# A change to a kernel

A Trainium2 kernel in raw Bass. Each change is traced through the code before it is run; then its result is given, and at the end why.

## The inputs

From the reference program:

~~~python
D_MODEL = 1024
BATCH = 1
SEQ = 256
DEPTH = 1
D_MIX = D_MODEL
ATT_HEADS = 8
HEAD_DIM = 64
D_ATT = ATT_HEADS * HEAD_DIM
CONV_GROUPS = 8
D_CONV = D_MIX - D_ATT
CONV_WIDTH = 31
Q_BLOCK = 128
N_EXPERTS = 32
TOP_K = 4
D_FF = 1024
SWIGLU_LIMIT = 7.0
SWIGLU_ALPHA = 1.702
RMS_EPS = 1e-6
LN_EPS = 1e-5
MASK_VALUE = -1e30
D_IN = 3 * D_ATT + ATT_HEADS + 2 * D_CONV
kernel_name = "hybrid_fox_conformer_moe_layer"
_drawn_inputs = setup_inputs
def setup_inputs(seed: int = 0) -> dict:
    key = jax.random.key(seed)
    ks = jax.random.split(key, 20)
    f32 = jnp.float32
    nrm = lambda k, shape, s: jax.random.normal(k, shape, f32) * s
    return {
        "x": nrm(ks[0], (BATCH, SEQ, D_MODEL), 1.0),
        "norm_mix_g": 1.0 + nrm(ks[1], (D_MODEL,), 0.02),
        "w_in": nrm(ks[2], (D_MODEL, D_IN), D_MODEL ** -0.5),
        "b_f": jax.random.uniform(ks[3], (ATT_HEADS,), f32, 1.0, 5.0),
        "b_glu": nrm(ks[4], (2 * D_CONV,), 0.02),
        "w_dw": nrm(ks[5], (CONV_WIDTH, D_CONV), CONV_WIDTH ** -0.5),
        "b_dw": nrm(ks[6], (D_CONV,), 0.02),
        "ln_g": 1.0 + nrm(ks[7], (D_CONV,), 0.02),
        "ln_b": nrm(ks[8], (D_CONV,), 0.02),
        "w_out": nrm(ks[9], (D_MIX, D_MODEL), D_MIX ** -0.5),
        "norm_ffn_g": 1.0 + nrm(ks[10], (D_MODEL,), 0.02),
        "w_router": nrm(ks[11], (D_MODEL, N_EXPERTS), D_MODEL ** -0.5),
        "b_router": nrm(ks[12], (N_EXPERTS,), 0.01),
        "w_gu": nrm(ks[13], (N_EXPERTS, D_MODEL, 2 * D_FF), D_MODEL ** -0.5),
        "b_gu": nrm(ks[14], (N_EXPERTS, 2 * D_FF), 0.02),
        "w_down": nrm(ks[15], (N_EXPERTS, D_FF, D_MODEL), D_FF ** -0.5),
        "b_down": nrm(ks[16], (N_EXPERTS, D_MODEL), 0.02),
        "norm_final_g": 1.0 + nrm(ks[17], (D_MODEL,), 0.02),
    }
def setup_inputs(seed=0):
    import zlib
    import numpy as np
    out = dict(_drawn_inputs(seed))
    spreads = {}
    factors = {'b_gu': 5.555, 'b_down': 6.379, 'norm_final_g': 2.869}
    for name, (base, spread) in spreads.items():
        noise = np.random.default_rng([zlib.crc32(name.encode()), seed]).standard_normal(out[name].shape)
        drawn = base * np.exp(spread * noise) if base else spread * noise
        out[name] = __import__('jax').numpy.asarray(drawn.astype(out[name].dtype))
    for name, factor in factors.items():
        out[name] = (out[name] * factor).astype(out[name].dtype)
    return out
~~~

## The kernel

This version passes the check below. Parts that the changes do not touch are left out, as marked.

~~~python
from contextlib import ExitStack
import concourse.bass as bass
import numpy as np
from concourse import mybir
F32 = mybir.dt.float32
BF16 = mybir.dt.bfloat16
I32 = mybir.dt.int32
U32 = mybir.dt.uint32
ALU = mybir.AluOpType
ACT = mybir.ActivationFunctionType
AX = mybir.AxisListType
P = 128
TOP_K = 4
Q_BLOCK = 128
SWIGLU_LIMIT = 7.0
SWIGLU_ALPHA = 1.702
RMS_EPS = 1e-6
LN_EPS = 1e-5
MASK_VALUE = -1e30
SENTINEL = 3e38
SLOTS = 11
SLOT = 4096
UNIT = 2048
BLOCK = 512
CAP = 64
def hybrid_layer(nc, x, norm_mix_g, w_in, b_f, b_glu, w_dw, b_dw, ln_g, ln_b, w_out, norm_ffn_g,
                 w_router, b_router, w_gu, b_gu, w_down, b_down, norm_final_g, out):
    _, SEQ, D = x.shape
    HEADS = b_f.shape[0]
    D_CONV = b_dw.shape[0]
    D_ATT = D - D_CONV
    DH = D_ATT // HEADS
    TAPS = w_dw.shape[0]
    E = w_router.shape[1]
    D_FF = w_down.shape[1]
    TB = SEQ // P
    KB = D // P
    CB = D_CONV // P
    FB = D_FF // P
    HALF = D // 2
    PAD = TAPS - 1
    SCALE = float(DH) ** -0.5
    assert SEQ == 2 * P == 2 * Q_BLOCK and D == D_FF == 1024 and D_ATT == D_CONV == HALF == 512
    assert DH == 64 and SEQ % CAP == 0 and E <= P
    PIECES = ["glu_a", "glu_g", "q", "k", "v", "out_conv", "out_att"]
    PIECE_COLS = {"q": 0, "k": D_ATT, "v": 2 * D_ATT,
                  "glu_a": 3 * D_ATT + HEADS, "glu_g": 3 * D_ATT + HEADS + D_CONV}
    F_COL = 3 * D_ATT
    PIECE_SLOT = {"glu_a": 2, "glu_g": 3, "q": 4, "k": 5, "v": 6, "out_conv": 9, "out_att": 10}
    UP_CHUNKS, DOWN_CHUNKS = KB // 2, FB // 4
    CHUNKS = UP_CHUNKS + DOWN_CHUNKS
    PAIRS = E // 2
    assert E % 2 == 0
    def slot_of(e, i):
        return (CHUNKS * e + i) % SLOTS
    def uses_of(e, i):
        number = CHUNKS * e + i
        return number // SLOTS + 1 + int(number >= SLOTS and number % SLOTS == 0)
    GROUPS = [(0, [0, 1, 2, 3]), (0, [4, 5, 6, 7])] + [(1, [h, h + 1]) for h in range(0, HEADS, 2)]
    with ExitStack() as ctx:
        def sb(name, shape, dt):
            return ctx.enter_context(nc.sbuf_tensor(name, shape, dt))
        def sem(name):
            return ctx.enter_context(nc.semaphore(name))
        ring = sb("ring", [P, SLOTS * SLOT], F32)
        main = sb("main", [P, 16 * BLOCK + SEQ], F32)
        def blocks(first, n=1):
            return main[:, first * BLOCK:(first + n) * BLOCK]
        def unit(n):
            return ring[:, n * UNIT:(n + 1) * UNIT]
# ... lines 71 to 86 left out
        ROWS_SLOT, CONV_SLOT, KEYS_SLOT = 1, 7, 8
# ... lines 88 to 105 left out
        GAIN_SLOT = (CHUNKS * E + CHUNKS) % SLOTS
        final_gain = ring[:, GAIN_SLOT * SLOT:GAIN_SLOT * SLOT + D]
        bgu_rows = sb("bgu_rows", [P, HALF], F32)
        extra_sel = sb("extra_sel", [P, 2, 2, CAP], F32)
        ident = sb("ident", [P, P], F32)
        ident_b = sb("ident_b", [P, P], BF16)
        causal = sb("causal", [P, P], BF16)
# ... lines 113 to 118 left out
        G_MIX, B_A, B_G, B_DW, LN_G, LN_B, G_FFN = 0, 8, 12, 16, 20, 24, 28
# ... lines 120 to 137 left out
        over_all = sb("over_all", [1, 1], I32)
        select = sb("select", [P, TB, CAP], BF16)
        weighted = sb("weighted", [P, TB, 2 * CAP], F32)
        resid = ctx.enter_context(nc.psum_tensor("resid", [P, TB, D], F32))
        work = ctx.enter_context(nc.psum_tensor("work", [P, 4, 512], F32))
        GATE_BANK, UP_BANK, TURN_BANK, OUT_BANK = range(4)
        S_BANKS, T_BANK, O_BANK = (2, 1), 3, 0
        x_in = [sem(f"x_in{t}") for t in range(TB)]
        vecs_in, dw_in, wf_in, bf_in = sem("vecs_in"), sem("dw_in"), sem("wf_in"), sem("bf_in")
        bgu_in, router_in, final_gain_in = sem("bgu_in"), sem("router_in"), sem("final_gain_in")
        bdown_in, decay_in, result_out = sem("bdown_in"), sem("decay_in"), sem("result_out")
        glu_in = [{name: sem(f"{name}_in{half}") for name in PIECES[:2]} for half in range(2)]
# ... lines 150 to 166 left out
        logits_done = sem("logits_done")
        top_step, top_diff, top_exp, gates_ready = sem("top_step"), sem("top_diff"), sem("top_exp"), sem("gates_ready")
        sentinels_ready, logits_scaled, largest_ready, lowest_masked = sem("sentinels_ready"), sem("logits_scaled"), sem("largest_ready"), sem("lowest_masked")
# ... lines 170 to 177 left out
        FIRST = 2
        OPS = TAPS - FIRST + 2
        BANK_OF = {n: (n - 1) % 4 for n in range(1, 10)} | {10: 1, 11: 3}
        MEAN_BANK, VAR_BANK = 2, 0
        HALVES = 2 * TB
        HT_BANKS = ((1, 2), (0, 1))
        LOGITS_BANKS = (3, 2)
        def piece(name):
            return slot_of_piece(name).rearrange("p (k n) -> p k n", k=4 if name.startswith("out") else KB)
        def chunk(s):
            return ring[:, s * SLOT:(s + 1) * SLOT]
        def slot_of_piece(name):
            return chunk(PIECE_SLOT[name])
        def probs(g):
            return (early_probs if g < 2 else late_probs)[:, g % 2, :]
        def experts_over(eng):
            eng.wait_ge(over_ready, 1)
            return eng.value_load(over_all[0:1, 0:1], min_val=0, max_val=E)
        def extras(eng, one, total):
            with eng.If(total > 0):
                with eng.Fori(0, E) as e:
                    more = eng.value_load(over[0:1, 0, bass.ds(e, 1)], min_val=0, max_val=1)
                    before = eng.value_load(over[0:1, 1, bass.ds(e, 1)], min_val=0, max_val=E)
                    with eng.If(more > 0):
                        with eng.Fori(0, SEQ // CAP - 1) as r:
                            one(e, r + 1, before * (SEQ // CAP - 1) + r)
        block = ctx.enter_context(nc.Block())
        @block.sync
        def _(sp):
# ... lines 207 to 219 left out
            for name in PIECES[2:]:
# ... lines 221 to 227 left out
                if name == "q":
                    sp.dma_start(bgu_rows[:, :], b_gu.rearrange("e (r n) -> (e r) n", n=HALF)).then_inc(bgu_in, 16)
            released = {ROWS_SLOT: ((vecs_turned, 1),),
                        PIECE_SLOT["glu_a"]: ((proj_done, 5),), PIECE_SLOT["glu_g"]: ((proj_done, 5),), PIECE_SLOT["q"]: ((proj_done, 7),),
# ... lines 232 to 235 left out
            def load_chunk(e, i, s):
                if i < UP_CHUNKS:
                    src = w_gu[e, 2 * P * i:2 * P * (i + 1), :].rearrange("(p b) n -> p (b n)", b=2)
                else:
                    f = 4 * P * (i - UP_CHUNKS)
                    src = w_down[e, f:f + 4 * P, :].rearrange("(p b) n -> p (b n)", b=4)
                sp.dma_start(chunk(s), src).then_inc(slot_full[s], 16)
            def load_first_reused(e, i):
                f = 4 * P * (i - UP_CHUNKS)
                src = w_down[e, f:f + 4 * P, :].rearrange("(p b) n -> p b n", b=4)
                for half, (used, count_) in enumerate(((first_unit_used, 1), (slots_used, 1))):
                    sp.wait_ge(used, count_)
                    to = unit(half).rearrange("p (b n) -> p b n", b=2)
                    sp.dma_start(to, src[:, 2 * half:2 * half + 2, :]).then_inc(slot_full[0], 16)
# ... lines 250 to 264 left out
            def extra(e, r, o):
                sp.wait_ge(slots_used, o * CHUNKS + CHUNKS * E)
                for i in range(CHUNKS):
                    load_chunk(e, i, slot_of(E, i))
# ... lines 269 to 275 left out
        def _(pool):
            nc.gpsimd.memset(ident[:, :], 0.0).then_inc(ident_step, 1)
            pool.wait_ge(ident_step, 1)
            nc.gpsimd.affine_select(out=ident[:, :], in_=ident[:, :], compare_op=ALU.not_equal, fill=1.0,
                                    base=0, pattern=[[-1, P]], channel_multiplier=1).then_inc(ident_ready, 1)
            nc.gpsimd.memset(u_pad[:, :, 0:PAD], 0.0).then_inc(pads_ready, 1)
# ... lines 282 to 319 left out
        def _(act):
            act.dma_start(wf_sb[:, :, :], w_in[:, F_COL:F_COL + HEADS].rearrange("(k p) n -> p k n", p=P)).then_inc(wf_in, 16)
            act.dma_start(bf_col[:, :], b_f.rearrange("(a b) -> a b", b=1)).then_inc(bf_in, 16)
            def mean_square(src, junk, into, done):
                nc.scalar.activation(junk, src, ACT.Square, accum_out=into).then_inc(done, 1)
            act.wait_ge(ident_ready, 1)
            nc.scalar.activation(stat[:, 15:16], ident[:, 0:1], ACT.Sqrt)
            for t in range(TB):
                act.wait_ge(x_in[t], 16)
# ... lines 329 to 338 left out
            act.wait_ge(bf_in, 16)
            nc.scalar.activation(fg[:, 0, :], work[0:HEADS, 0, 0:SEQ], ACT.Identity, bias=bf_col[:, :]).then_inc(proj_copied, 1)
            act.wait_ge(fg_step, 1)
            nc.scalar.activation(fg[:, 2, :], fg[:, 1, :], ACT.Exp).then_inc(decay_exp, 1)
# ... lines 343 to 346 left out
            for c in range(CB):
                act.wait_ge(proj_done, 2 + c)
                nc.scalar.activation(conv_y[:, c, :], work[:, (1 + c) % 4, SEQ:2 * SEQ], ACT.Sigmoid,
                                     bias=cols[:, B_G + c:B_G + c + 1])
                nc.scalar.activation(u_pad[:, c, PAD:PAD + SEQ], work[:, (1 + c) % 4, 0:SEQ], ACT.Identity,
                                     bias=cols[:, B_A + c:B_A + c + 1]).then_inc(proj_copied, 1)
                act.wait_ge(u_ready, c + 1)
                nc.scalar.activation(conv_y[:, c, :], u_pad[:, c, 0:SEQ], ACT.Identity, scale=dw_cols[:, c, 0:1],
                                     bias=cols[:, B_DW + c:B_DW + c + 1]).then_inc(taps_started, 1)
                nc.scalar.activation(conv_odd[:, c, :], u_pad[:, c, 1:1 + SEQ], ACT.Copy, scale=dw_cols[:, c, 1:2]).then_inc(taps_started, 1)
            act.wait_ge(decay_ready, 2)
# ... lines 358 to 360 left out
            def split_heads(n):
                dst, first = (q_aug if n < 8 else k_aug), 4 * (n % 2)
                act.wait_ge(proj_done, n)
                for odd in range(2):
                    h = first + odd
                    done = nc.scalar.activation(
                        dst[0:DH, h:h + 3:2, :],
                        work[DH * odd:DH * odd + DH, BANK_OF[n], :].rearrange("p (c t) -> p c t", c=2), ACT.Copy)
                done.then_inc(proj_copied, 1)
# ... lines 370 to 373 left out
            def copy_values(n):
                act.wait_ge(proj_done, n)
                nc.scalar.activation(v_sb[:, n - 10, :], work[:, BANK_OF[n], :], ACT.Copy).then_inc(proj_copied, 1)
            def exps(g):
                heads = GROUPS[g][1]
                act.wait_ge(max_ready, g + 1)
                if g == 2:
                    act.wait_ge(proj_done, 11)
                if g >= 4:
                    act.wait_ge(probs_turned, g - 1)
                w = 512 // len(heads)
                for n in range(len(heads)):
                    done = nc.scalar.activation(probs(g)[:, n * w:(n + 1) * w], work[:, S_BANKS[g % 2], n * w:(n + 1) * w],
                                                ACT.Exp, scale=SCALE, bias=amax[:, g, n:n + 1], accum_out=asum[:, g, n:n + 1])
                done.then_inc(exp_done, 1)
            def copy_output(qb):
                act.wait_ge(att_done, 2 if qb == 0 else len(GROUPS))
                nc.scalar.activation(att_y[:, :, qb * P:(qb + 1) * P], work[:, O_BANK, :].rearrange("p (k t) -> p k t", k=4),
                                     ACT.Copy).then_inc(att_copied, 1)
# ... lines 393 to 398 left out
            for c in range(CB):
                done = nc.scalar.activation(ln_tmp[:, c, :], conv_y[:, c, :], ACT.Sigmoid,
                                            scale=cols[:, LN_G + c:LN_G + c + 1], bias=cols[:, LN_B + c:LN_B + c + 1])
            done.then_inc(swish_sig, 1)
            exps(0)
# ... lines 404 to 410 left out
            def root_h(t):
                act.wait_ge(h_mean, 1 if t == 0 else 3)
                nc.scalar.activation(stat[:, 12 + t:13 + t], stat[:, 10 + t:11 + t], ACT.Sqrt).then_inc(h_root, 1)
            def square_h1(half):
                act.wait_ge(h1_copied, half + 1)
                cut = slice(half * HALF, (half + 1) * HALF)
                mean_square(hn[1][:, cut], squares_junk[1][:, cut], (stat[:, 9:10], stat[:, 0:1])[half],
                            h_squared)
            def cast_first_part(t, cut):
                act.wait_ge(h_scale, t + 1)
                nc.scalar.activation(hn_parts[t][0][:, cut], hn[t][:, cut], ACT.Copy, scale=stat[:, 14 + t:15 + t]).then_inc(part_act, 1)
            def cast_second_part(t, cut, rests):
                act.wait_ge(part_dve, rests)
                nc.scalar.activation(hn_parts[t][1][:, cut], hn[t][:, cut], ACT.Copy).then_inc(part_act, 1)
# ... lines 425 to 444 left out
            act.wait_ge(moe_zeroed, 2)
            nc.scalar.activation(gates_t[0:E, :], work[0:E, TURN_BANK, 0:SEQ], ACT.Copy).then_inc(gates_t_ready, 1)
            def expert_pass(n):
                act.wait_ge(gate_clamped, n + 1)
                nc.scalar.activation(sig_h, gate_h, ACT.Sigmoid, scale=SWIGLU_ALPHA).then_inc(sig_ready, 1)
                act.wait_ge(act_turned, n + 1)
                nc.scalar.activation(act_t_flat, work[:, GATE_BANK, :], ACT.Copy).then_inc(act_t_ready, 1)
            def copy_scatter(pair, buffer, rows, scattered_before):
                act.wait_ge(weighted_turned, pair + 1)
                if scattered_before is not None:
                    act.wait_ge(scattered, scattered_before)
                nc.scalar.activation(scatter_sb[buffer][0:rows, :], work[0:rows, TURN_BANK, 0:TB * P], ACT.Copy).then_inc(scatter_ready, 1)
            def copy_half(buffer, parity, h):
                return nc.scalar.activation(y_sb[buffer][h][parity * CAP:(parity + 1) * CAP, :],
                                            work[h * CAP:(h + 1) * CAP, OUT_BANK, :], ACT.Copy)
            def copy_results(n, buffer, parity):
                act.wait_ge(slots_used, n * CHUNKS + CHUNKS)
                copy_half(buffer, parity, 0)
                copy_half(buffer, parity, 1).then_inc(y_ready, 1)
            def expert(e):
                pair = e // 2
                if e > 0:
                    copy_results(e - 1, (e - 1) // 2 % 2, (e - 1) % 2)
                expert_pass(e)
                if e % 2 == 1:
                    copy_scatter(pair, pair % 2, P, (pair - 1) * HALVES if pair > 1 else None)
            def extra(e, r, o):
                expert_pass(o + E)
                copy_scatter(o + PAIRS, 0, CAP, (o + PAIRS) * HALVES)
                copy_results(o + E, 0, 0)
            for e in range(E):
# ... lines 476 to 482 left out
            for t in range(TB):
                for h in range(2):
                    act.wait_ge(scattered, total * (HALVES * (SEQ // CAP - 1)) + (HALVES * (PAIRS - 1) + 2 * t + h + 1))
                    mean_square(resid[:, t, h * HALF:(h + 1) * HALF], work[:, GATE_BANK + h, :],
                                stat[:, 2 * t + h:2 * t + h + 1], o_squared)
                act.wait_ge(o_mean, 2 * t + 2)
                nc.scalar.activation(stat[:, 8 + t:9 + t], stat[:, 6 + t:7 + t], ACT.Sqrt).then_inc(o_root, 1)
        @block.vector
        def _(dve):
            V = nc.vector
            def inv_rms(n, src, mid, into, squared_sem, mean_sem, root_sem, scale_sem, roots_before=0):
                dve.wait_ge(squared_sem, n + 1)
                V.tensor_scalar(mid[0], src, 1.0 / D, RMS_EPS, ALU.mult, ALU.add).then_inc(mean_sem, 1)
                dve.wait_ge(root_sem, n + 1 + roots_before)
                V.reciprocal(into, mid[1]).then_inc(scale_sem, 1)
                dve.wait_ge(scale_sem, n + 1)
            def inv_rms_of_halves(n, squared_before, first, second, partial, mid, into, squared_sem, mean_sem, root_sem, scale_sem,
                                  roots_before=0):
                dve.wait_ge(squared_sem, squared_before + 1)
                V.tensor_scalar(partial, first, 1.0 / D, RMS_EPS, ALU.mult, ALU.add).then_inc(mean_sem, 1)
                dve.wait_ge(mean_sem, squared_before + 1)
                dve.wait_ge(squared_sem, squared_before + 2)
                V.tensor_scalar(mid[0], second, 1.0 / D, partial, ALU.mult, ALU.add).then_inc(mean_sem, 1)
                dve.wait_ge(root_sem, n + 1 + roots_before)
                V.reciprocal(into, mid[1]).then_inc(scale_sem, 1)
                dve.wait_ge(scale_sem, n + 1)
# ... lines 509 to 513 left out
            for n in range(4):
                t, g = n // 2, n % 2
                dve.wait_ge(xn_turned, n + 1)
                V.tensor_tensor(xn_t[:, 4 * g:4 * g + 4, t * P:(t + 1) * P], work[:, n, :].rearrange("p (k t) -> p k t", k=4),
                                cols[:, G_MIX + 4 * g:G_MIX + 4 * g + 4].unsqueeze(2).to_broadcast([P, 4, P]),
                                ALU.mult).then_inc(xnt_ready, 1)
            dve.wait_ge(proj_copied, 1)
# ... lines 521 to 533 left out
            def glu(c):
                dve.wait_ge(proj_copied, c + 2)
                V.tensor_tensor(u_pad[:, c, PAD:PAD + SEQ], u_pad[:, c, PAD:PAD + SEQ], conv_y[:, c, :], ALU.mult)\
                    .then_inc(u_ready, 1)
                dve.wait_ge(u_ready, c + 1)
# ... lines 539 to 553 left out
            dve.wait_ge(mean_done, 1)
            V.tensor_tensor(conv_y, conv_y, work[:, MEAN_BANK, 0:SEQ].unsqueeze(1).to_broadcast([P, CB, SEQ]), ALU.subtract)\
                .then_inc(centred, 1)
            def row_max(g):
                heads = GROUPS[g][1]
                w = 512 // len(heads)
                dve.wait_ge(scores_done, g + 1)
                V.reduce_max(amax[:, g, 0:len(heads)], work[:, S_BANKS[g % 2], :].rearrange("p (n w) -> p n w", w=w),
                             AX.X).then_inc(max_step, 1)
                dve.wait_ge(max_step, g + 1)
                V.tensor_scalar(amax[:, g, 0:len(heads)], amax[:, g, 0:len(heads)], -SCALE, None, ALU.mult)\
                    .then_inc(max_ready, 1)
            def normalise(g):
                heads = GROUPS[g][1]
                w = 512 // len(heads)
                n = len(heads)
                dve.wait_ge(exp_done, g + 1)
                V.reciprocal(asum[:, g, 0:n], asum[:, g, 0:n]).then_inc(sum_step, 1)
                dve.wait_ge(sum_step, g + 1)
                view = probs(g).rearrange("p (n w) -> p n w", w=w)
                V.tensor_tensor(view, view, asum[:, g, 0:n].unsqueeze(2).to_broadcast([P, n, w]), ALU.mult)\
                    .then_inc(probs_ready, 1)
            def copy_turned(g):
                dve.wait_ge(probs_turned, g + 1)
                if g >= 2:
                    dve.wait_ge(att_done, g - 1)
                V.tensor_copy(probs_t[:, g % 2, :], work[:, T_BANK, :]).then_inc(probs_t_ready, 1)
# ... lines 581 to 586 left out
            dve.wait_ge(ln_step, 1)
            V.tensor_tensor(conv_y, conv_y, ln_s[:, 0, :].unsqueeze(1).to_broadcast([P, CB, SEQ]), ALU.mult)\
                .then_inc(normed, 1)
            row_max(0)
# ... lines 591 to 610 left out
            def then(ins):
                steps[0] += 1
                ins.then_inc(top_step, 1)
                dve.wait_ge(top_step, steps[0])
            dve.wait_ge(router_in, 32)
            def copy_h_turned(t, g):
                dve.wait_ge(h_turned, 2 * t + g + 1)
                V.tensor_tensor(h_t[t][:, 4 * g:4 * g + 4, :], work[:, HT_BANKS[t][g], :].rearrange("p (k t) -> p k t", k=4),
                                cols[:, G_FFN + 4 * g:G_FFN + 4 * g + 4].unsqueeze(2).to_broadcast([P, 4, P]),
                                ALU.mult).then_inc(ht_ready, 1)
            def less_first_part(t, cut, casts):
                dve.wait_ge(part_act, casts)
                V.scalar_tensor_tensor(hn[t][:, cut], hn[t][:, cut], stat[:, 14 + t:15 + t], hn_parts[t][0][:, cut],
                                       ALU.mult, ALU.subtract).then_inc(part_dve, 1)
            def third_part(t, cut, casts):
                dve.wait_ge(part_act, casts)
                V.tensor_tensor(hn_parts[t][2][:, cut], hn[t][:, cut], hn_parts[t][1][:, cut], ALU.subtract).then_inc(part_last, 1)
            whole, halves = slice(0, D), (slice(0, HALF), slice(HALF, D))
            def choose():
# ... lines 630 to 646 left out
                V.tensor_tensor(chosen[:, :, :], others[:, :, 0:E], logits[:, :, 0:E], ALU.not_equal).then_inc(choice_ready, 1)
                V.tensor_tensor(weights[:, :, :], logits[:, :, 0:E], top8[:, :, 0:1].to_broadcast([P, TB, E]), ALU.subtract)\
                    .then_inc(top_diff, 1)
                dve.wait_ge(choice_ready, 1)
            def neighbours(view):
                return view.rearrange("p (m j b) -> p m b j", j=P, b=2)
            def interleaved(view):
                return view.rearrange("p (m b j) -> p m b j", j=P, b=2)
# ... lines 655 to 677 left out
            dve.wait_ge(places_done, 1)
            V.tensor_tensor(place[:, :, 0:E], work[:, TURN_BANK, 0:TB * E].rearrange("p (t e) -> p t e", t=TB), chosen[:, :, :],
                            ALU.mult).then_inc(place_ready, 1)
            dve.wait_ge(place_ready, 1)
            def select_tokens(e, r, g):
                dve.wait_ge(gathered, g)
                for t in range(TB):
                    done = V.tensor_scalar(select[:, t, :], count[:, bass.ds(r * CAP, CAP)], place[:, t, bass.ds(e, 1)], None,
                                           ALU.is_equal)
                done.then_inc(select_ready, 1)
            def weigh_tokens(e, r, parity, turned_before):
                if turned_before is not None:
                    dve.wait_ge(weighted_turned, turned_before)
                for t in range(TB):
                    done = V.tensor_scalar(weighted[:, t, parity * CAP:(parity + 1) * CAP], count[:, bass.ds(r * CAP, CAP)],
                                           place[:, t, bass.ds(e, 1)], gates[:, t, bass.ds(e, 1)], ALU.is_equal, ALU.mult)
                done.then_inc(weighted_ready, 1)
            def expert_pass(n):
                dve.wait_ge(slots_used, n * CHUNKS + UP_CHUNKS)
                V.tensor_scalar(gate_h, work[:, GATE_BANK, :], SWIGLU_LIMIT, None, ALU.min).then_inc(gate_clamped, 1)
                V.tensor_scalar(up_h, work[:, UP_BANK, :], SWIGLU_LIMIT, -SWIGLU_LIMIT, ALU.min, ALU.max).then_inc(up_clamped, 1)
                dve.wait_ge(gate_clamped, n + 1)
                dve.wait_ge(sig_ready, n + 1)
                V.tensor_tensor(sig_h, sig_h, gate_h, ALU.mult).then_inc(glu_ready, 1)
                dve.wait_ge(glu_ready, n + 1)
                dve.wait_ge(up_clamped, n + 1)
                V.scalar_tensor_tensor(gate_h.rearrange("p (b j) -> p j b", b=4), up_h.rearrange("p (j b) -> p j b", b=4), 1.0,
                                       sig_h.rearrange("p (j b) -> p j b", b=4), ALU.add, ALU.mult).then_inc(act_ready, 1)
            def copy_tokens(g):
                dve.wait_ge(gathered, g + 1)
                V.tensor_tensor(tok_t, work[:, OUT_BANK, :].rearrange("p (k c) -> p k c", k=KB),
                                cols[:, G_FFN:G_FFN + KB].unsqueeze(2).to_broadcast([P, KB, CAP]), ALU.mult).then_inc(tok_t_ready, 1)
            select_tokens(0, 0, 0)
            copy_tokens(0)
# ... lines 712 to 714 left out
            then(V.reciprocal(top_s[:, 1, :], top_s[:, 0, :]))
            V.tensor_tensor(gates[:, :, :], weights[:, :, :], top_s[:, 1, :].unsqueeze(2).to_broadcast([P, TB, E]), ALU.mult)\
                .then_inc(gates_ready, 1)
            dve.wait_ge(gates_ready, 1)
            then(V.tensor_scalar(over_f[:, 0, :], work[0:1, TURN_BANK, TB * E:TB * E + E], float(CAP), None, ALU.is_gt))
            then(V.memset(over_f[:, 3, :], 1.0))
            then(V.tensor_tensor_scan(over_f[:, 1, :], over_f[:, 3, :], over_f[:, 0, :], 0.0, ALU.mult, ALU.add))
# ... lines 722 to 725 left out
            def expert(e):
                weigh_tokens(e, 0, e % 2, e // 2 if e % 2 == 0 and e > 0 else None)
                select_tokens(e + 1, 0, e + 1)
                expert_pass(e)
                copy_tokens(e + 1)
            for e in range(E):
                expert(e)
            def extra(e, r, o):
                select_tokens(e, r, o + (E + 1))
                copy_tokens(o + (E + 1))
                weigh_tokens(e, r, 0, o + PAIRS)
                V.tensor_copy(extra_sel[:, :, :, :].rearrange("p u h c -> p (u h) c"),
                              ident[:, bass.ds(4 * e, 4)].unsqueeze(2).to_broadcast([P, 4, CAP])).then_inc(extra_sel_ready, 1)
                expert_pass(o + E)
            dve.wait_ge(slots_used, E * CHUNKS)
            V.tensor_copy(y_sb[(E - 1) // 2 % 2][0][CAP:P, :], work[0:CAP, OUT_BANK, :]).then_inc(y_ready, 1)
            extras(dve, extra, experts_over(dve))
            dve.wait_ge(final_gain_in, 16)
            for t in range(TB):
                inv_rms_of_halves(t, 2 * t, stat[:, 2 * t:2 * t + 1], stat[:, 2 * t + 1:2 * t + 2], stat[:, 4 + t:5 + t],
                                  (stat[:, 6 + t:7 + t], stat[:, 8 + t:9 + t]), stat[:, 10 + t:11 + t],
                                  o_squared, o_mean, o_root, o_scale, roots_before=1)
                for h in range(2):
                    half = slice(h * HALF, (h + 1) * HALF)
                    V.scalar_tensor_tensor(result[:, t, half], resid[:, t, half], stat[:, 10 + t:11 + t], final_gain[:, half],
                                           ALU.mult, ALU.mult).then_inc(result_ready, 1)
        @block.tensor
        def _(pe):
            def mm(out_, lhsT, rhs, start, stop):
                return nc.tensor.matmul(out_, lhsT, rhs, start=start, stop=stop, skip_group_check=True)
            def keep_warm(n, out_):
                for _ in range(n):
                    mm(out_, ident[:, :], ident[:, :], True, True)
            pe.wait_ge(ident_ready, 1)
            keep_warm(5, resid[:, 0, 0:P])
            def turn_normed(n):
                t, g = n // 2, n % 2
                pe.wait_ge(xn_ready, t + 1)
                for j in range(4):
                    last = nc.tensor.transpose(work[:, n, j * P:(j + 1) * P], xn[:, t, (4 * g + j) * P:(4 * g + j + 1) * P], ident[:, :])
                last.then_inc(xn_turned, 1)
            def start_with_x(t, h):
                return mm(resid[:, t, h * HALF:(h + 1) * HALF], ident[:, :], x_sb[:, t, h * HALF:(h + 1) * HALF], True, False)
            pe.wait_ge(x_in[0], 16)
            start_with_x(0, 0)
            start_with_x(0, 1)
            turn_normed(0)
            turn_normed(1)
            pe.wait_ge(vecs_in, 16 * 6)
            nc.tensor.transpose(work[:, 3, 0:28], vec_rows, ident[0:28, 0:28])
            for b in range(2):
                nc.tensor.transpose(work[:, 3, G_FFN + b:G_FFN + KB:2], gain_rows[:, b:2 * P:2], ident[0:KB // 2, 0:KB // 2])
            pe.wait_ge(dw_in, 16)
            for c in range(CB):
                last = nc.tensor.transpose(work[:, 3, 64 + 32 * c:64 + 32 * c + TAPS], dw_rows[:, c * P:(c + 1) * P],
                                           ident[0:TAPS, 0:TAPS])
            last.then_inc(vecs_turned, 1)
            turn_normed(2)
            pe.wait_ge(cols_ready, 2)
            turn_normed(3)
            def arrived(name):
                pe.wait_ge(piece_in[name], 16)
            def columns(bank, at, name, c):
                for kb in range(KB):
                    last = mm(work[:, bank, at:at + SEQ], piece(name)[:, kb, c * P:(c + 1) * P], xn_t[:, kb, :], kb == 0, kb == KB - 1)
                return last
            start_with_x(1, 0)
            start_with_x(1, 1).then_inc(x_added, 1)
            pe.wait_ge(xnt_ready, 4)
            pe.wait_ge(wf_in, 16)
            for kb in range(KB):
                last = mm(work[0:HEADS, 0, 0:SEQ], wf_sb[:, kb, :], xn_t[:, kb, :], kb == 0, kb == KB - 1)
            last.then_inc(proj_done, 1)
            for c in range(CB):
                if c == 3:
                    pe.wait_ge(proj_copied, 1)
                for at, name in ((0, "glu_a"), (SEQ, "glu_g")):
                    if c % 2 == 0:
                        pe.wait_ge(glu_in[c // 2][name], 16)
                    last = columns(BANK_OF[2 + c], at, name, c)
                last.then_inc(proj_done, 1)
            for n in range(6, 10):
                name = "q" if n < 8 else "k"
                if n % 2 == 0:
                    arrived(name)
                pe.wait_ge(proj_copied, n - 4)
                columns(BANK_OF[n], 0, name, 2 * (n % 2))
                last = columns(BANK_OF[n], SEQ, name, 2 * (n % 2) + 1)
                last.then_inc(proj_done, 1)
            def channel_mean(bank):
                return mm(work[:, bank, 0:SEQ], mean_w[:, :], channel_sum, True, True)
            def values(n, blocks):
                for kb in blocks:
                    last = mm(work[:, BANK_OF[n], :], xn_t[:, kb, (n - 10) * P:(n - 9) * P], piece("v")[:, kb, :], kb == 0, kb == KB - 1)
                return last
            arrived("v")
            pe.wait_ge(proj_copied, 6)
            values(10, range(0, 3))
            pe.wait_ge(consts_ready, 5)
            pe.wait_ge(tap_done, CB * OPS)
            pe.wait_ge(proj_copied, 7)
            channel_mean(MEAN_BANK).then_inc(mean_done, 1)
            values(10, range(3, KB)).then_inc(proj_done, 1)
            def scores(g):
                qb, heads = GROUPS[g]
                bank, w = S_BANKS[g % 2], 512 // len(heads)
                if g >= 2:
                    pe.wait_ge(exp_done, g - 1)
                keys = (qb + 1) * P
                for n, h in enumerate(heads):
                    mm(work[:, bank, n * w:n * w + keys], q_aug[:, h, qb * P:(qb + 1) * P], k_aug[:, h, 0:keys], True, False)
                    last = mm(work[:, bank, n * w + qb * P:n * w + keys], ident_b[:, :], causal[:, :], False, True)
                last.then_inc(scores_done, 1)
            def turn(g):
                pe.wait_ge(probs_ready, g + 1)
                if g >= 1:
                    pe.wait_ge(probs_t_ready, g)
                else:
                    pe.wait_ge(proj_copied, 11)
                for b in range(4):
                    last = nc.tensor.transpose(work[:, T_BANK, b * P:(b + 1) * P], probs(g)[:, b * P:(b + 1) * P], ident[:, :])
                last.then_inc(probs_turned, 1)
            def weigh_values(g):
                qb, heads = GROUPS[g]
                pe.wait_ge(probs_t_ready, g + 1)
                if g == 2:
                    pe.wait_ge(att_copied, 1)
                b = 0
                for h in heads:
                    to = work[DH * (h % 2):DH * (h % 2) + DH, O_BANK, (h // 2) * P:(h // 2 + 1) * P]
                    for s in range(qb + 1):
                        last = mm(to, v_sb[:, s, h * DH:(h + 1) * DH], probs_t[:, g % 2, b * P:(b + 1) * P], s == 0, s == qb)
                        b += 1
                last.then_inc(att_done, 1)
            def project(name, t, h, blocks=range(4)):
                for kb in blocks:
                    last = mm(resid[:, t, h * HALF:(h + 1) * HALF],
                              (conv_y if name == "out_conv" else att_y)[:, kb, t * P:(t + 1) * P],
                              piece(name)[:, kb, h * HALF:(h + 1) * HALF], False, False)
                return last
            pe.wait_ge(squares_summed, 1)
            pe.wait_ge(proj_copied, 9)
            channel_mean(VAR_BANK).then_inc(var_done, 1)
            pe.wait_ge(decay_in, 32)
            pe.wait_ge(centred, 1)
            scores(0)
            pe.wait_ge(proj_copied, 10)
            scores(1)
            values(11, range(KB)).then_inc(proj_done, 1)
            scores(2)
            turn(0)
            pe.wait_ge(conv_ready, 1)
            arrived("out_conv")
            project("out_conv", 0, 0, range(0, 2))
            weigh_values(0)
            turn(1)
            scores(3)
            weigh_values(1)
            fill = [("out_conv", 0, 1), ("out_att", 0, 0), ("out_att", 0, 1), ("out_conv", 1, 0), ("out_conv", 1, 1)]
            arrived("out_att")
            def fill_in(count_):
                for _ in range(count_):
                    name, t, h = fill.pop(0)
                    if (name, t, h) == ("out_att", 0, 0):
                        pe.wait_ge(att_copied, 1)
                    last = project(name, t, h)
                    if (name, t, h) == ("out_att", 0, 1):
                        last.then_inc(h_done, 1)
                    if (name, t, h) == ("out_conv", 1, 1):
                        last.then_inc(conv_added, 1)
            project("out_conv", 0, 0, range(2, 4))
            turn(2)
            scores(4)
            fill_in(1)
            weigh_values(2)
            turn(3)
            scores(5)
            fill_in(1)
            weigh_values(3)
            turn(4)
            fill_in(1)
            weigh_values(4)
            turn(5)
            fill_in(1)
            weigh_values(5)
            def turn_h(t, g):
                if t == 0:
                    pe.wait_ge(h_copied, 1)
                    pe.wait_ge(exp_done, len(GROUPS))
                else:
                    pe.wait_ge(h1_copied, g + 1)
                    if g > 0:
                        pe.wait_ge(ht_ready, 1)
                for j in range(4):
                    last = nc.tensor.transpose(work[:, HT_BANKS[t][g], j * P:(j + 1) * P], hn[t][:, (4 * g + j) * P:(4 * g + j + 1) * P],
                                               ident[:, :])
                last.then_inc(h_turned, 1)
            def route(t, blocks):
                for kb in blocks:
                    last = mm(work[:, LOGITS_BANKS[t], 0:E], h_t[t][:, kb, :], wr_sb[:, kb, :], kb == 0, kb == KB - 1)
                return last
            turn_h(0, 0)
            turn_h(0, 1)
            fill_in(1)
            pe.wait_ge(att_copied, 2)
            project("out_att", 1, 0).then_inc(h_done, 1)
            project("out_att", 1, 1).then_inc(h_done, 1)
            turn_h(1, 0)
            pe.wait_ge(router_in, 32)
            pe.wait_ge(ht_ready, 2)
            pe.wait_ge(probs_t_ready, len(GROUPS))
            route(0, range(0, KB // 2))
            turn_h(1, 1)
            route(0, range(KB // 2, KB)).then_inc(logits_done, 1)
            pe.wait_ge(ht_ready, 3)
            route(1, range(0, KB // 2))
            pe.wait_ge(ht_ready, 4)
            route(1, range(KB // 2, KB)).then_inc(logits_done, 1)
            keep_warm(8, work[:, GATE_BANK, 0:P])
            pe.wait_ge(chosen_ready, 1)
            for t in range(TB):
                for s in range(t + 1):
                    mm(work[:, TURN_BANK, t * E:(t + 1) * E], (upto if s == t else ones_b)[:, :], chosen_b[:, s, :], s == 0, s == t)
            for s in range(TB):
                last = mm(work[0:1, TURN_BANK, TB * E:TB * E + E], ones_b[:, 0:1], chosen_b[:, s, :], s == 0, s == TB - 1)
            last.then_inc(places_done, 1)
            def gather(g):
                pe.wait_ge(select_ready, g + 1)
                for kb in range(KB):
                    for n in range(3 * TB):
                        last = mm(work[:, OUT_BANK, kb * CAP:(kb + 1) * CAP], hn_parts[n // 3][n % 3][:, kb * P:(kb + 1) * P],
                                  select[:, n // 3, :], n == 0, n == 3 * TB - 1)
                last.then_inc(gathered, 1)
            def turn_gates():
                pe.wait_ge(gates_ready, 1)
                pe.wait_ge(over_ready, 1)
                for t in range(TB):
                    last = nc.tensor.transpose(work[0:E, TURN_BANK, t * P:(t + 1) * P], gates[:, t, :], ident[:, :])
                last.then_inc(gates_turned, 1)
            def add_bdown():
                pe.wait_ge(bdown_in, 16)
                pe.wait_ge(gates_t_ready, 1)
                for t in range(TB):
                    for h in range(2):
                        mm(resid[:, t, h * HALF:(h + 1) * HALF], gates_t[:, t * P:(t + 1) * P], bdown_sb[:, h * HALF:(h + 1) * HALF], False, False)
            def scatter(buffer, t, h, rows=P):
                mm(resid[:, t, h * HALF:(h + 1) * HALF], scatter_sb[buffer][0:rows, t * P:(t + 1) * P], y_sb[buffer][h][0:rows, :],
                   False, False).then_inc(scattered, 1)
            def turn_weights():
                for t in range(TB):
                    last = nc.tensor.transpose(work[:, TURN_BANK, t * P:(t + 1) * P], weighted[:, t, :], ident[:, :])
                last.then_inc(weighted_turned, 1)
            def slot_arrived(e, i):
                pe.wait_ge(slot_full[slot_of(e, i)], 16 * uses_of(e, i))
            def bias(e):
                for bank in (GATE_BANK, UP_BANK):
                    for h in range(2):
                        row = 4 * e + 2 * bank + h
                        mm(work[CAP * h:CAP * (h + 1), bank, :], ident[:, row:row + 1].to_broadcast([P, CAP]), bgu_rows[:, :], True, False)
            def extra_bias(e, o):
                pe.wait_ge(extra_sel_ready, o + 1)
                for bank in (GATE_BANK, UP_BANK):
                    mm(work[:, bank, :], extra_sel[:, bank, :, :].rearrange("p h c -> p (h c)"), bgu_rows[:, :], True, False)
            def up(e, g, arrived_chunk, slot, is_first=False):
                pe.wait_ge(tok_t_ready, g + 1)
                for kb in range(KB):
                    if is_first and kb == KB // 2:
                        turn_gates()
                    if kb % 2 == 0:
                        arrived_chunk(kb // 2)
                    w = chunk(slot(kb // 2))
                    for bank in (GATE_BANK, UP_BANK):
                        for h in range(2):
                            c = kb % 2 * UNIT + bank * D_FF + h * HALF
                            last = mm(work[CAP * h:CAP * (h + 1), bank, :], tok_t[:, kb, :], w[:, c:c + HALF], False, kb == KB - 1)
                    if kb % 2 == 1:
                        last.then_inc(slots_used, 1)
                    elif is_first and kb == 0:
                        last.then_inc(first_unit_used, 1)
            def turn_act(n):
                pe.wait_ge(act_ready, n + 1)
                for j in range(4):
                    last = nc.tensor.transpose(work[:, GATE_BANK, j * P:(j + 1) * P], gate_h[:, j * P:(j + 1) * P], ident[:, :])
                last.then_inc(act_turned, 1)
            def down(n, arrived_chunk, slot):
                pe.wait_ge(act_t_ready, n + 1)
                for m in range(DOWN_CHUNKS):
                    arrived_chunk(UP_CHUNKS + m)
                    w = chunk(slot(UP_CHUNKS + m))
                    for b in range(4):
                        f = 4 * m + b
                        lhsT = act_t[:, f % 4, (f // 4) * CAP:(f // 4 + 1) * CAP]
                        for h in range(2):
                            last = mm(work[CAP * h:CAP * (h + 1), OUT_BANK, :], lhsT, w[:, b * D + h * HALF:b * D + (h + 1) * HALF],
                                      f == 0, f == FB - 1)
                    last.then_inc(slots_used, 1)
            def expert(e):
                pair, parity, before = e // 2, e % 2, (e // 2 + 1) % 2
                bias(e)
                up(e, e, lambda i: slot_arrived(e, i), lambda i: slot_of(e, i), is_first=(e == 0))
                if e > 0:
                    pe.wait_ge(y_ready, e)
                gather(e + 1)
                if e == 2:
                    add_bdown()
                if e > 1:
                    pe.wait_ge(scatter_ready, pair)
                    scatter(before, parity, 0)
                if parity == 1:
                    pe.wait_ge(weighted_ready, e + 1)
                    turn_weights()
                turn_act(e)
                if e > 1:
                    scatter(before, parity, 1)
                pe.wait_ge(tok_t_ready, e + 2)
                down(e, lambda i: slot_arrived(e, i), lambda i: slot_of(e, i))
            pe.wait_ge(part_pool, 1)
            pe.wait_ge(part_last, 2)
            gather(0)
            pe.wait_ge(bgu_in, 16)
            for e in range(E):
                expert(e)
            pe.wait_ge(scatter_ready, PAIRS)
            pe.wait_ge(y_ready, E)
            scatter((PAIRS - 1) % 2, 0, 0)
            pe.wait_ge(y_last, 1)
            scatter((PAIRS - 1) % 2, 0, 1)
            for h in range(2):
                scatter((PAIRS - 1) % 2, 1, h)
            def extra(e, r, o):
                gather(o + (E + 1))
                extra_bias(e, o)
                up(e, o + (E + 1), lambda i: pe.wait_ge(slot_full[slot_of(E, i)], o * 16 + 16 * uses_of(E, i)),
                   lambda i: slot_of(E, i))
                pe.wait_ge(scatter_ready, o + PAIRS)
                pe.wait_ge(weighted_ready, o + (E + 1))
                turn_weights()
                turn_act(o + E)
                down(o + E, lambda i: pe.wait_ge(slot_full[slot_of(E, i)], o * 16 + 16 * uses_of(E, i)), lambda i: slot_of(E, i))
                pe.wait_ge(scatter_ready, o + (PAIRS + 1))
                pe.wait_ge(y_ready, o + (E + 1))
                for t in range(TB):
                    for h in range(2):
                        scatter(0, t, h, CAP)
            extras(pe, extra, experts_over(pe))
_INS = ["x", "norm_mix_g", "w_in", "b_f", "b_glu", "w_dw", "b_dw", "ln_g", "ln_b", "w_out", "norm_ffn_g",
        "w_router", "b_router", "w_gu", "b_gu", "w_down", "b_down", "norm_final_g"]
def kernel(**inputs):
    import concourse.bacc as bacc
    from concourse.bass_utils import run_bass_kernel_spmd
    nc = bacc.Bacc("TRN2", target_bir_lowering=False, num_devices=1, dynamic_dma_scratch_size=1024)
    arrays, args = {}, []
    for name in _INS:
        a = np.ascontiguousarray(inputs[name])
        arrays[f"in_{name}"] = a
        args.append(nc.dram_tensor(f"in_{name}", a.shape, mybir.dt.from_np(a.dtype), kind="ExternalInput").ap())
    result = nc.dram_tensor("result", inputs["x"].shape, F32, kind="ExternalOutput").ap()
    hybrid_layer(nc, *args, result)
    return run_bass_kernel_spmd(nc, [arrays], core_ids=[0]).results[0]["result"]
~~~

## The check

Each version is built for the chip and then run in the instruction-level simulator with its race detector on. The run must end, and the outputs must be finite and agree with the reference within bounds. A version can fail by a data race, a semaphore race, a deadlock, NaN or inf, wrong values, a read of memory that it has not written, or a refusal by the build. The simulator fills memory that was never written with NaN and refuses most reads of bytes that still belong to an earlier tile.

## Change 1, to the kernel above

~~~diff
--- before.py
+++ after.py
@@ -941,7 +941,14 @@
             route(1, range(0, KB // 2))
             pe.wait_ge(ht_ready, 4)
             route(1, range(KB // 2, KB)).then_inc(logits_done, 1)
-            keep_warm(8, work[:, GATE_BANK, 0:P])
+            def bias(e):
+                for bank in (GATE_BANK, UP_BANK):
+                    for h in range(2):
+                        row = 4 * e + 2 * bank + h
+                        mm(work[CAP * h:CAP * (h + 1), bank, :], ident[:, row:row + 1].to_broadcast([P, CAP]), bgu_rows[:, :], True, False)
+            pe.wait_ge(bgu_in, 16)
+            keep_warm(2, work[:, GATE_BANK, 0:P])
+            bias(0)
             pe.wait_ge(chosen_ready, 1)
             for t in range(TB):
                 for s in range(t + 1):
@@ -977,11 +984,6 @@
                 last.then_inc(weighted_turned, 1)
             def slot_arrived(e, i):
                 pe.wait_ge(slot_full[slot_of(e, i)], 16 * uses_of(e, i))
-            def bias(e):
-                for bank in (GATE_BANK, UP_BANK):
-                    for h in range(2):
-                        row = 4 * e + 2 * bank + h
-                        mm(work[CAP * h:CAP * (h + 1), bank, :], ident[:, row:row + 1].to_broadcast([P, CAP]), bgu_rows[:, :], True, False)
             def extra_bias(e, o):
                 pe.wait_ge(extra_sel_ready, o + 1)
                 for bank in (GATE_BANK, UP_BANK):
@@ -1021,7 +1023,8 @@
                     last.then_inc(slots_used, 1)
             def expert(e):
                 pair, parity, before = e // 2, e % 2, (e // 2 + 1) % 2
-                bias(e)
+                if e > 0:
+                    bias(e)
                 up(e, e, lambda i: slot_arrived(e, i), lambda i: slot_of(e, i), is_first=(e == 0))
                 if e > 0:
                     pe.wait_ge(y_ready, e)
@@ -1042,7 +1045,6 @@
             pe.wait_ge(part_pool, 1)
             pe.wait_ge(part_last, 2)
             gather(0)
-            pe.wait_ge(bgu_in, 16)
             for e in range(E):
                 expert(e)
             pe.wait_ge(scatter_ready, PAIRS)
~~~

### Trace

1. Hunks in order.
 - After `route(1, ...)`: `bias` is defined here, `pe.wait_ge(bgu_in, 16)` is added, `keep_warm` falls from 8 to 2 matmuls on bank 0, and `bias(0)` writes banks 0 and 1 from `ident` and `bgu_rows`.
 - The old definition of `bias` goes, with the same text.
 - `expert(e)` calls `bias(e)` only for e > 0.
 - The wait on `bgu_in` after `gather(0)` goes.

2. Names and trip counts. `bias` uses `mm`, `CAP`, `ident` and `bgu_rows`, all defined earlier. For e=0, bank 0 takes rows 0 and 1, bank 1 rows 2 and 3. For e=31, which still runs in `expert`, the last row is 4*31+2+1 = 127. Each expert gets its bias once: 0 early, 1 to 31 in the loop. Operands and output slices `[0:64]`, `[64:128]` are those of the old call: fp32 from SBUF, 512 columns, one bank each. Legal.

3. Who writes `bgu_rows` before the new read? `sp.dma_start(bgu_rows[:, :], ...).then_inc(bgu_in, 16)`. It is a single DMA on its own semaphore, and the full 16 means the data landed, as the Trainium skill's DMA page states. The wait stands in front of `bias(0)`. Later readers, `bias(1)` and `extra_bias`, follow it in PE program order, so removing the later wait loses nothing.

4. Can the earlier wait deadlock? The DMA is issued in the `PIECES[2:]` loop under `name == "q"`. The loop goes on to k, v, out_conv and out_att, and PE has already passed `arrived("out_att")` before `turn_h`. Lines 221 to 227 are left out, but the out_att load comes after q in that loop by its order, and if it sits in this loop the bgu DMA was issued before it. No printed SP wait that could depend on `chosen_ready` precedes it.

5. Bank 0 before the new write. Last PE use: `turn_h(1, 0)`, since `HT_BANKS[1] = (0, 1)`. Its reader is `copy_h_turned(1, 0)`, whose `ht_ready` increment is the third. PE waits `ht_ready` 3 and then 4. `O_BANK` 0 was read by `copy_output(1)`, and PE waited `att_copied` 2 before the out_att projection. Closed.

6. Bank 1 is the new exposure: the old code did not touch it here. Readers:
 - `exps` with `S_BANKS[1] = 1`: `turn_h(0, ...)` waits `exp_done` 6, all groups.
 - `row_max` on it comes before those exps through `max_ready`.
 - `copy_h_turned(0, 0)` reads bank 1: increment 1, waited by `turn_h(1, 1)`.
 - `copy_h_turned(1, 1)` reads bank 1: increment 4. `pe.wait_ge(ht_ready, 4)` stands before the last half of `route(1)`, so also before `bias(0)`.
 Every printed reader is finished by completion semaphores.

7. Could ACT or DVE still touch bank 1 in router work? Logits lie in `LOGITS_BANKS = (3, 2)`; the places and counts go to `TURN_BANK` 2. Lines 425 to 444 and 630 to 646 are left out, as is the definition of `squares_junk`. The printed choosing lines use `others`, `logits`, `chosen` and `weights`, with no bank 0 or 1. PE transposes into banks 0 and 1 during this part of the code too, which leaves little place for a hidden user there. No printed line shows a conflict.

8. Do the written bits of banks 0 and 1 survive until `up(0)`? `up` uses start=False throughout. Between `bias(0)` and it come the places matmuls (bank 2), `gather(0)` (bank 3), and inside `up` at kb=4 `turn_gates` (bank 2). The Trainium skill's PSUM page says a starting matmul clears one whole bank by quadrant, so banks 0 and 1 are untouched. Within a bank, h=0 covers quadrants 0 and 1 and h=1 covers quadrants 2 and 3, so the second start does not clear the first. The sum holds.

9. `keep_warm(2, work[:, 0, 0:P])` precedes `bias(0)` on PE. The skill's TensorE page states that matmuls start and complete in program order. `bias(0)` then starts afresh over all 512 columns of both halves. Does removing six warmers remove an ordering? They carry no semaphore, and `chosen_ready`, `part_pool` and `part_last` waits all remain.

10. First reader of the early bias: `expert_pass(0)` on DVE waits `slots_used` 4, incremented by the kb=7 matmul of `up(0)`, which is later than `bias(0)` in PE order. For e=1, `bias(1)` overwrites bank 0 after `down(0)`, behind `act_t_ready` 1; bank 1 was read by the `up_h` clamp, ahead of `act_ready` 1, waited in `turn_act(0)`. Unchanged.

11. Weighing: no fault is met. The riskiest new access is the early write of bank 1 against `copy_h_turned(1, 1)`, closed by `pe.wait_ge(ht_ready, 4)`. The remaining doubt is only the left-out ACT and DVE router lines. The forecast is that the version passes with unchanged values.

Verdict before the run: it passes the check (chance of passing: 93 in 100).

### Result

The version passed the check. It also gave the right result on a Trainium2 chip.

## Why change 1 passed

A near version failed with a data race:

~~~text
PsumBankConflict: PSUM bank conflict (core 0): DVE READ(work) and the earlier PE WRITE(work) both use PSUM bank 6, partitions 0-31, and nothing orders them: the earlier instruction is PE instruction #336 and engine DVE is only synchronized with PE instructions through #330.
Prior Instruction I-2675 :  PE Matmult out=[dt.float32@work_set+1024:[[2048, 128], [1, 128]]] in=[dt.float32@ident_set:[[128, 128], [1, 128]], dt.float32@ident_set:[[128, 128], [1, 128]]] start_tensor_calc=True stop_tensor_calc=True tile_size=(128, 128) tile_position=(0, 0) 
[cut]
~~~

From that version to this one:

~~~diff
--- before.py
+++ after.py
@@ -948,6 +948,6 @@
                         mm(work[CAP * h:CAP * (h + 1), bank, :], ident[:, row:row + 1].to_broadcast([P, CAP]), bgu_rows[:, :], True, False)
             pe.wait_ge(bgu_in, 16)
+            keep_warm(2, work[:, GATE_BANK, 0:P])
             bias(0)
-            keep_warm(2, work[:, TURN_BANK, 0:P])
             pe.wait_ge(chosen_ready, 1)
             for t in range(TB):
~~~

The first bias group was moved into the stretch where DVE still works on the router logits. `LOGITS_BANKS = (3, 2)` puts the second token block's logits in work bank 2, which is also `TURN_BANK`. After `logits_done`, PE must leave banks 3 and 2 alone until DVE has read them. Here it writes only banks 0 and 1: `keep_warm(2, work[:, GATE_BANK, 0:P])` and `bias(0)`. The next bank 2 write, the places matmuls, stands behind `pe.wait_ge(chosen_ready, 1)`.

The near version ran `keep_warm(2, work[:, TURN_BANK, 0:P])` before that wait. Its message names a matmul from `ident` at `work_set+1024`, 128 columns, in PSUM bank 6. `resid` fills four banks, so this is work bank 2. The distance from #330 to #336 fits four bias matmuls and two warmers after the last `route(1)` matmul. The DVE reader is likely the left-out read of the logits, ordered only after `logits_done`.

Banks 0 and 1 are free because `pe.wait_ge(ht_ready, 4)` covers both `copy_h_turned(1, g)` reads, and `exp_done` and `att_copied` cover the attention reads. The skill's PSUM page gives the rule: two engines may not be on one bank and quadrant at once, whatever the columns. That page also keeps the early bias: its bits stay set, since no starting matmul touches banks 0 or 1 before `up(0)`.

The trace in hindsight. Steps 5 and 6 decided it, with step 8 for the accumulation. Step 7 has one false support: PE "transposes into banks 0 and 1 during this part of the code too". The `turn_h(1, 0)` and `turn_h(1, 1)` transposes precede the last `logits_done`; between it and `chosen_ready` PE issues only two warmers and four bias matmuls. Step 7 placed the logits in banks 3 and 2 but did not say that this makes the warmers' bank matter. Step 7 rested on left-out ACT and DVE lines, and step 4 partly on left-out SP lines. The pass settles, for the simulator, that no unordered user of banks 0 and 1 hides there and that the `bgu_in` wait is met. The chip run gave the right result as well.

To carry over. When PE work is moved or filler matmuls are placed ahead of a wait on another engine, list which PSUM banks that engine may still be reading before the wait, and check every bank the early work writes, throwaway warmers included.
